# A change to a kernel

A Trainium2 kernel in Tile. Each change is traced through the code before it is run; then its result is given, and at the end why.

## The inputs

From the reference program:

~~~python
D_MODEL = 1024
BATCH = 1
SEQ = 512
DEPTH = 1
MEM_LEN = 256
HG_HEADS = 4
HG_KEY_DIM = 128
HG_VAL_DIM = 128
HG_KW = HG_HEADS * HG_KEY_DIM
HG_VW = HG_HEADS * HG_VAL_DIM
HG_CHUNK = 64
ATT_Q_HEADS = 8
ATT_KV_HEADS = 2
ATT_GROUP = ATT_Q_HEADS // ATT_KV_HEADS
ATT_HEAD_DIM = 64
ATT_QW = ATT_Q_HEADS * ATT_HEAD_DIM
ATT_KVW = ATT_KV_HEADS * ATT_HEAD_DIM
WINDOW = 128
ATT_BLOCK = 128
ROPE_THETA = 500000.0
ROT_DIM = ATT_HEAD_DIM // 4
MEM_HEADS = 4
MEM_HEAD_DIM = D_MODEL // MEM_HEADS
D_FF = 2816
CONV_WIDTH = 3
NORM_EPS = 1e-6
IN_SPLITS = (HG_KW, HG_KW, HG_KW, HG_VW, HG_VW, ATT_QW, ATT_KVW, ATT_KVW, D_MODEL, D_MODEL)
IN_COLS = sum(IN_SPLITS)
SPLIT_IDX = [int(c) for c in np.cumsum(IN_SPLITS)[:-1]]
DEPTH_2 = 2
N_EVEN = (DEPTH_2 + 1) // 2
N_ODD = DEPTH_2 // 2
POOL_WINDOWS = (2, 4, 8, 16)
POOL_GROUPS = len(POOL_WINDOWS)
POOL_DIM = D_MODEL // 2
POOL_GROUP_DIM = POOL_DIM // POOL_GROUPS
MLA_HEADS = 8
QK_NOPE_DIM = D_MODEL // 16
Q_BLOCK = 128
def setup_inputs(seed=0):
    out = dict(first_inputs(seed))
    for name, value in second_inputs(seed + 1).items():
        if name != "x":
            out[name + "_2"] = value
    return out
def setup_inputs(seed=0):
    import zlib
    import numpy as np
    out = dict(_drawn_inputs(seed))
    spreads = {}
    factors = {'norm_mix': 3.517,
     'hg_norm': 5.359,
     'attn_sink': 64.0,
     'norm_mem': 8.0,
     'norm_mem_kv': 8.0,
     'norm_ffn': 2.682,
     'conv_b': 7.71,
     'a_q_a_norm_2': 8.0,
     'a_kv_a_norm_2': 5.766,
     'a_q_head_norm_2': 8.0,
     'a_k_head_norm_2': 8.0,
     'ffn2_norm_2': 7.688,
     'a_pool_scale_2': 7.448}
    for name, (base, spread) in spreads.items():
        noise = np.random.default_rng([zlib.crc32(name.encode()), seed]).standard_normal(out[name].shape)
        drawn = base * np.exp(spread * noise) if base else spread * noise
        out[name] = __import__('jax').numpy.asarray(drawn.astype(out[name].dtype))
    for name, factor in factors.items():
        out[name] = (out[name] * factor).astype(out[name].dtype)
    return out
~~~

## The kernel

This version passes the check below. Parts that the changes do not touch are left out, as marked.

~~~python
from contextlib import ExitStack
import numpy as np
import concourse.bass as bass
import concourse.tile as tile
from concourse import mybir
from concourse._compat import with_exitstack
F32 = mybir.dt.float32
F32R = mybir.dt.float32r
U8 = mybir.dt.uint8
I32 = mybir.dt.int32
AF = mybir.ActivationFunctionType
ALU = mybir.AluOpType
AX = mybir.AxisListType
S = 512
D = 1024
M = 256
NF = 22
HF = NF // 2
EPS = 1e-6
BIG = 3.0e38
TINY = 2.0 ** -60
LEVELS = (32, 16, 8, 4, 2, 1)
PCOLS = {}
# ... lines 24 to 33 left out
NPAR = _n
CCOLS = {}
# ... lines 36 to 39 left out
NCST = _n
NMSK = 32 * 5
def ts(i, n=128):
    return slice(i * n, (i + 1) * n)
@with_exitstack
def two_blocks(ctx: ExitStack, tc: tile.TileContext, a: dict, out: bass.AP, upto=99):
    nc = tc.nc
    one = ctx.enter_context(tc.tile_pool(name="one", bufs=1))
    wp = ctx.enter_context(tc.tile_pool(name="wp", bufs=3))
    tp = ctx.enter_context(tc.tile_pool(name="tp", bufs=3))
    phase = [one]
    def slot(tag, shape=(128, 512), dt=F32, pool=None):
        return (pool or one).tile(list(shape), dt, tag=tag, name=tag)
    def mslot(i):
        return phase[0].tile([128, 520], F32, tag=f"s{i}", name=f"s{i}")
    def tmp(n=512, dt=F32):
        return tp.tile([128, 520], dt, tag="tmp", name="tmp")[:, :n]
    def ctmp(n=512):
        return phase[0].tile([128, 512], F32, tag="ctmp", name="ctmp", bufs=3)[:, :n]
    pcount = [0]
    banks = [None, 0]
    def set_banks(**bufs):
        if banks[0] is not None:
            banks[0].__exit__(None, None, None)
        banks[0] = tc.tile_pool(name="pp", bufs=1, space=bass.MemoryType.PSUM, reuse_waits="tile")
        banks[1] = banks[0].__enter__()
        banks.append(bufs)
    ctx.callback(lambda: banks[0].__exit__(None, None, None))
    def bank(tag):
        bufs = banks[-1]
        tag = tag if tag in bufs else "pc" if "pc" in bufs else "pg"
        return banks[1].tile([128, 512], F32, tag=tag, name=tag, bufs=bufs[tag])
    def psum():
        return bank("pg")
    def cpsum():
        return bank("pc")
    def npsum():
        return bank("pn")
    def opsum():
        return bank("po")
    par = one.tile([128, NPAR], F32, name="par")
    cst = one.tile([128, NCST], F32, name="cst")
    msk = one.tile([128, NMSK], U8, name="msk")
    nc.sync.dma_start(par, a["par"])
    x = [one.tile([128, 512], F32, name=f"x{c}") for c in range(8)]
    def P(name, i, n=1):
        o = PCOLS[name] + i
        return par[:, o:o + n]
    def C(name, n, i=0):
        o = CCOLS[name] + i
        return cst[:, o:o + n]
    ident = C("ident", 128)
    ones = C("ones", 128)
    extra = [None, 0]
    def weights(src, n, view=None):
# ... lines 95 to 99 left out
        wr = pool.tile([128, 1024], F32, tag="wr" + sfx, name="wr", bufs=bufs + (sfx == ""))
        wh = pool.tile([128, 1024], F32R, tag="wh" + sfx, name="wh", bufs=bufs)
        wl = pool.tile([128, 1024], F32R, tag="wl" + sfx, name="wl", bufs=bufs)
        nc.sync.dma_start(wr[:, :n] if view is None else view(wr[:, :n]), src)
        nc.scalar.copy(wh[:, :n], wr[:, :n])
        nc.vector.tensor_tensor(wl[:, :n], wr[:, :n], wh[:, :n].bitcast(F32), ALU.subtract)
        return wh, wl
    def mm3(ps, lh, ll, rh, rl, first, last):
        nc.tensor.matmul(ps, lh, rh, start=first, stop=False)
        nc.tensor.matmul(ps, lh, rl, start=False, stop=False)
        nc.tensor.matmul(ps, ll, rh, start=False, stop=last)
    def split(src, ht, lt):
        nc.scalar.copy(ht, src)
        nc.vector.tensor_tensor(lt, src, ht.bitcast(F32), ALU.subtract)
    def split_g(src, g, ht, lt):
        nc.scalar.activation(ht, src, AF.Copy, scale=g)
        nc.vector.scalar_tensor_tensor(lt, src, g, ht.bitcast(F32), ALU.mult, ALU.subtract)
    def unit(w, n, kc, cols=128):
        return weights(w[n], kc * cols, lambda t: t.rearrange("p (k m) -> p k m", k=kc))
    def project(w, n, kc, ah, al, ps=None, cols=128, w0=None):
        wh, wl = unit(w, n, kc, cols) if w0 is None else w0
        ps = psum() if ps is None else ps
        for k in range(kc):
            mm3(ps, wh[:, ts(k, cols)], wl[:, ts(k, cols)], ah[k], al[k], k == 0, k == kc - 1)
        return ps
    def project2(w, n, kc, ah, al):
        wh, wl = weights(w[n:n + 2].rearrange("n p k m -> p n k m"), 2 * kc * 128,
                         lambda t: t.rearrange("p (n k m) -> p n k m", n=2, k=kc))
        res = []
        for j in range(2):
            ps = psum()
            for k in range(kc):
                o = ts(j * kc + k)
                mm3(ps, wh[:, o], wl[:, o], ah[k], al[k], k == 0, k == kc - 1)
            res.append(ps)
        return res
    class Acc:
        def __init__(self, tag):
            self.t = (phase[0] if tag == "acc2" else one).tile([128, 512], F32, tag=tag, name=tag, bufs=1)
            self.n = 0
        def add(self, src, scale=1.0, last=False, n=512, eng=None):
            if self.n == 0:
                nc.scalar.activation(self.t[:, :n], src, AF.Square, scale=scale)
            else:
                q = tmp(n)
                nc.scalar.activation(q, src, AF.Square, scale=scale)
                (nc.vector if last else eng or nc.gpsimd).tensor_tensor(self.t[:, :n], self.t[:, :n], q, ALU.add)
            self.n += 1
    def keep(n=4):
        keep.i = (keep.i + 1) % 8
        return one.tile([128, 8], F32, tag=f"kp{keep.i}", name="kp")[:, :n]
    keep.i = 0
    def small(n=8):
        return tp.tile([128, 16], F32, tag="sm", name="sm", bufs=12)[:, :n]
    mhalf = one.tile([128, 8], F32, name="mhalf")
    nc.vector.memset(mhalf, -0.5)
    def colsum(src, nt=4, rows=128, ps=None, o=0):
        r = rows if isinstance(rows, slice) else slice(0, rows)
        ps = npsum() if ps is None else ps
        for i in range(nt):
            nc.tensor.matmul(ps[:, o + i:o + i + 1], src[r, ts(i)], ones[r, 0:1], start=True, stop=True)
        return ps
    def rsqrt(ms, n):
        r = keep(n)
        nc.gpsimd.tensor_tensor(r, ms, mhalf[:, :n], ALU.pow)
        return r
    def rstd(src, width, nt=4, rows=128):
        ps = colsum(src, nt, rows)
        ms = small(nt)
        nc.vector.tensor_scalar(ms, ps[:, :nt], 1.0 / width, EPS, ALU.mult, ALU.add)
        return rsqrt(ms, nt)
    def spread_ps(col, nt=4):
        ps = npsum()
        for i in range(nt):
            nc.tensor.matmul(ps[:, ts(i)], col[:, i:i + 1].to_broadcast([128, 128]), ident, start=True, stop=True)
        return ps
    def spread(col, nt=4, tag="rb"):
        ps = spread_ps(col, nt)
        pool, bufs = (one, 2) if tag == "rb" else (phase[0], 1)
        rb = pool.tile([128, 512], F32, tag=tag, name=tag, bufs=bufs)[:, :nt * 128]
        nc.scalar.copy(rb, ps[:, :nt * 128])
        return rb
    xh = [None] * 8
    xl = [None] * 8
    def xtiles(c):
        xh[c] = slot(f"xh{c}", dt=F32R)
        xl[c] = slot(f"xl{c}", dt=F32R)
    class Prep:
        def __init__(self, gain, i0=0):
            self.gain, self.i0 = gain, i0
            self.acc = Acc("acc")
        def operand(self, c):
            xtiles(c)
            split_g(x[c], P(self.gain, self.i0 + c), xh[c], xl[c])
        def __call__(self, c):
            self.operand(c)
            self.acc.add(x[c], last=c == 7)
        def finish_col(self):
            self.col = rstd(self.acc.t, D)
        def finish_row(self):
            self.rb = spread(self.col)
    def hslot(i):
        return slot(f"hh{i}", dt=F32R), slot(f"hl{i}", dt=F32R)
    def residual(ps, c, rb=None, f=1.0):
        if rb is None:
            nc.vector.tensor_tensor(x[c], x[c], ps, ALU.add)
        else:
            t = tmp()
            nc.vector.scalar_tensor_tensor(t, ps, f, rb, ALU.mult, ALU.mult)
            nc.vector.tensor_tensor(x[c], x[c], t, ALU.add)
    def ffn(prep, gate, up, goff, uoff, wd, factor, nxt, conv=False):
        for half in range(2):
            hh, hl = [], []
            for j in range(HF):
                n = half * HF + j
                pg = project(gate, goff + n, 8, xh, xl)
                if n == 0:
                    prep.finish_col()
                pu = project(up, uoff + n, 8, xh, xl)
                if n == 0:
                    prep.finish_row()
                rb = prep.rb
                if conv:
                    g = tmp(514)
                    nc.gpsimd.memset(g[:, 0:1], 0.0)
                    nc.gpsimd.memset(g[:, 513:514], 0.0)
                    nc.vector.tensor_tensor(g[:, 1:513], pg, rb, ALU.mult)
                    y = ctmp()
                    nc.scalar.activation(y, g[:, 0:512], AF.Identity, scale=P("conv_w", n), bias=P("conv_b", n))
                    for k in (1, 2):
                        nc.vector.scalar_tensor_tensor(
                            y, g[:, k:k + 512], P("conv_w", 22 * k + n), y, ALU.mult, ALU.add)
                else:
                    y = ctmp()
                    nc.vector.tensor_tensor(y, pg, rb, ALU.mult)
                nc.scalar.activation(y, y, AF.Silu)
                nc.vector.tensor_tensor(y, y, pu, ALU.mult)
                h, l = hslot((half * HF + j) % 12)
                split(y, h, l)
                hh.append(h)
                hl.append(l)
            for c in range(8):
                ps = psum()
                for k0, k1 in ((0, 6), (6, HF)):
                    kk = half * HF
                    wh, wl = weights(wd[c][:, kk + k0:kk + k1], (k1 - k0) * 128,
                                     lambda t: t.rearrange("p (k m) -> p k m", m=128))
                    for k in range(k0, k1):
                        mm3(ps, wh[:, ts(k - k0)], wl[:, ts(k - k0)], hh[k], hl[k], k == 0, k == HF - 1)
                residual(ps, c, prep.rb, factor)
                if half == 1:
                    nxt(c)
    def dump():
        for c in range(8):
            nc.sync.dma_start(out[ts(c)], x[c])
    def steps(gen, n):
        for _ in range(n):
            if next(gen, gen) is gen:
                return
    mixers = tc.tile_pool(name="mix", bufs=1)
    phase[0] = mixers.__enter__()
    set_banks(pg=3, pc=4, po=1)
    QR, FZF, FZB, GR, QA, KA, VA, GTR, GTA = 0, 4, 8, 12, 16, 20, 21, 22, 30
    win = a["w_in"]
    nc.sync.dma_start(x[0], a["x"][ts(0)])
    w_ka = unit(win, KA, 8)
    for c in range(1, 4):
        nc.sync.dma_start(x[c], a["x"][ts(c)])
    w_va = unit(win, VA, 8)
    for c in range(4, 8):
        nc.sync.dma_start(x[c], a["x"][ts(c)])
    nc.sync.dma_start(cst, a["cst"])
    posi = slot("hh0", dt=I32)
    nc.sync.dma_start(posi, bass.AP(a["positions"].tensor, 0, [[0, 128], [1, 512]]))
    nc.scalar.copy(small(8), mhalf)
    prep = Prep("norm_mix")
    for c in range(8):
        prep.operand(c)
    for c in range(8):
        prep.acc.add(x[c], eng=nc.vector)
    ps_ka = project(win, KA, 8, xh, xl, w0=w_ka)
    prep.finish_col()
    ps_va = project(win, VA, 8, xh, xl, w0=w_va)
    prep.finish_row()
    rb, rcol = prep.rb, prep.col
    cos, sin = slot("hl6"), slot("hl7")
    ang, kq, ta = ctmp(), ctmp(), ctmp()
    nc.vector.tensor_copy(ang, posi)
    nc.vector.tensor_scalar(ang, ang, C("invf", 1), None, ALU.mult)
    nc.vector.tensor_scalar(kq, ang, float(1.0 / (2 * np.pi)), 12582912.0, ALU.mult, ALU.add)
    nc.vector.tensor_scalar(kq, kq, -12582912.0, None, ALU.add)
    c1, c2 = 6.28125, 0.0019340515136718750
    for cc in (c1, c2, float(2 * np.pi - c1 - c2)):
        nc.vector.scalar_tensor_tensor(ang, kq, -cc, ang, ALU.mult, ALU.add)
    pi32 = float(np.float32(3.1415925))
    nc.vector.tensor_scalar(ang, ang, pi32, -pi32, ALU.min, ALU.max)
    nc.scalar.activation(ta, ang, AF.Abs)
    nc.vector.tensor_scalar(ta, ta, -1.0, float(np.pi / 2), ALU.mult, ALU.add)
    nc.scalar.activation(sin, ang, AF.Sin)
    nc.scalar.activation(cos, ta, AF.Sin)
    nc.vector.tensor_scalar(sin, sin, C("sgn", 1), None, ALU.mult)
    lbt = one.tile([128, 32], F32, name="lbt")
    lb, fa, fb = lbt[:, 0:8], lbt[:, 8:16], lbt[:, 16:24]
    for d in range(2):
        l0, l1 = P("lower_bounds", 8 * d, 4), P("lower_bounds", 8 * d + 4, 4)
        mx, e0, e1 = small(4), small(4), small(4)
        nc.vector.tensor_tensor(mx, l0, l1, ALU.max)
        nc.vector.tensor_tensor(e0, l0, mx, ALU.subtract)
        nc.vector.tensor_tensor(e1, l1, mx, ALU.subtract)
        nc.scalar.activation(e0, e0, AF.Exp)
        nc.scalar.activation(e1, e1, AF.Exp)
        nc.vector.tensor_tensor(e1, e1, e0, ALU.add)
        nc.vector.reciprocal(e1, e1)
        nc.vector.tensor_tensor(lb[:, ts(d, 4)], e0, e1, ALU.mult)
    nc.vector.tensor_scalar(fa, lb, -0.5, 0.5, ALU.mult, ALU.add)
    nc.vector.tensor_tensor(fb, lb, fa, ALU.add)
    tinyc = one.tile([128, 1], F32, name="tinyc")
    nc.vector.memset(tinyc, TINY)
    nsink = one.tile([128, 8], F32, name="nsink")
    nc.vector.tensor_scalar(nsink, P("attn_sink", 0, 8), -1.0, None, ALU.mult)
    scan = phase[0].tile([128, 520], F32, name="scan")
    nc.gpsimd.memset(scan, 1.0)
    nc.gpsimd.memset(scan.rearrange("p (c i) -> p c i", i=65)[:, :, 0:1], 0.0)
    SWAP = [(i + 8) % 16 if i < 16 else i for i in range(32)]
    def rotated(ps, dst):
        t, u = tmp(), tmp()
        nc.vector.tensor_tensor(t, ps, rb, ALU.mult)
        nc.vector.stream_shuffle(u, t, SWAP)
        nc.gpsimd.tensor_tensor(t, t, cos, ALU.mult)
        nc.vector.tensor_tensor(u, u, sin, ALU.mult)
        nc.vector.tensor_tensor(dst, t, u, ALU.add)
    va = slot("hl5")
    ka = slot("hl4", dt=F32R)
    kt = ctmp()
    rotated(ps_ka, kt)
    nc.scalar.copy(ka, kt)
    vt = tmp()
    nc.vector.tensor_tensor(vt, ps_va, rb, ALU.mult)
    ps = opsum()
    for i in range(4):
        nc.tensor.transpose(ps[:, ts(i)], vt[:, ts(i)], ident)
    nc.scalar.copy(va, ps)
    qa = []
    for c in range(4):
        t, h, l = tmp(), slot(f"hl{c}", dt=F32R), slot(f"hh{8 + c}", dt=F32R)
        rotated(project(win, QA + c, 8, xh, xl), t)
        split(t, h, l)
        qa.append((h, l))
    kal = slot("hl6", dt=F32R)
    nc.vector.tensor_tensor(kal, kt, ka.bitcast(F32), ALU.subtract)
    mskf = ctmp(NMSK)
    nc.sync.dma_start(mskf, a["msk"])
    nc.vector.tensor_copy(msk, mskf)
    def gla_proj(h):
        b = h % 2
        q = mslot(b)[:, :512]
        t, u = tmp(), tmp()
        nc.vector.tensor_tensor(t, project(win, QR + h, 8, xh, xl), rb, ALU.mult)
        nc.scalar.activation(u, t, AF.Tanh, scale=0.5)
        nc.vector.scalar_tensor_tensor(q, u, 1.0, t, ALU.add, ALU.mult)
        nc.vector.tensor_scalar(q, q, float(0.5 * 128 ** -0.5), None, ALU.mult)
        res = [q]
        yield
        for d, z in ((0, FZF), (1, FZB)):
            t = tmp()
            nc.vector.tensor_tensor(t, project(win, z + h, 8, xh, xl), rb, ALU.mult)
            nc.scalar.activation(t, t, AF.Tanh, scale=0.5)
            i = 4 * d + h
            nc.vector.tensor_scalar(t, t, fa[:, i:i + 1], fb[:, i:i + 1], ALU.mult, ALU.add)
            k = mslot(2 + 2 * d + b)[:, :512]
            nc.vector.tensor_scalar(k, t, -1.0, 1.0, ALU.mult, ALU.add)
            cc = mslot(6 + 2 * d + b)
            cv = cc.rearrange("p (c i) -> p c i", i=65)
            nc.gpsimd.memset(cv[:, :, 0:1], 0.0)
            nc.scalar.activation(cv[:, :, 1:65], t.rearrange("p (c i) -> p c i", i=64), AF.Ln, bias=tinyc)
            nc.vector.tensor_tensor_scan(cc, scan, cc, 0.0, ALU.mult, ALU.add)
            res += [k, cv]
            if d == 1:
                heads[h] = res
            yield
    heads = {}
    def gx(dt=F32):
        return phase[0].tile([128, 512], dt, tag="gx", name="gx", bufs=4)
    def gla_core(h):
        q, kf, cf, kb, cb = heads[h]
        incf, incb = cf[:, :, 1:65], cb[:, :, 0:64]
        s4 = phase[0].tile([128, 2560], F32, tag="big", name="big")
        sd = s4.rearrange("p (a b) -> p a b", b=640)[:, :, 0:128]
        sb = phase[0].tile([128, 128], F32, tag="sb", name="sb", bufs=2)
        sb3 = sb.rearrange("p (a b) -> p a b", b=32)
        def blocks(lt, rt):
            ps = cpsum()
            for i in range(4):
                for j in range(4):
                    o = ts(4 * i + j, 32)
                    nc.tensor.matmul(ps[ts(j, 32), ts(i, 32)], lt[:, o], rt[:, o], start=True, stop=True)
            return ps[:, 0:128]
        ks = ctmp()
        nc.gpsimd.tensor_tensor(ks, kf, kb, ALU.add)
        nc.scalar.copy(sb, blocks(q, ks))
        yield
        for li, m in enumerate(LEVELS):
            nb = 32 // m
            sh = [128, 8, nb, m]
            ka_, qa_ = gx(), gx()
            half = lambda t, s: t.rearrange("p (c b t j) -> p c b t j", c=8, t=2, j=m)[:, :, :, s, :]
            flat = lambda t, s: t.rearrange("p (b t j) -> p b t j", t=2, j=m)[:, :, s, :]
            inner = lambda t, s: t.rearrange("p c (b t j) -> p c b t j", t=2, j=m)[:, :, :, s, :]
            bdf, bdb = [c[:, :, 0:64].rearrange("p c (b j) -> p c b j", j=2 * m)[:, :, :, m:m + 1].to_broadcast(sh)
                        for c in (cf, cb)]
            nc.gpsimd.tensor_tensor(half(ka_, 0), bdf, inner(incf, 0), ALU.subtract)
            nc.gpsimd.tensor_tensor(half(qa_, 1), inner(incf, 1), bdf, ALU.subtract)
            nc.gpsimd.tensor_tensor(half(ka_, 1), inner(incb, 1), bdb, ALU.subtract)
            nc.gpsimd.tensor_tensor(half(qa_, 0), bdb, inner(incb, 0), ALU.subtract)
            nc.scalar.activation(ka_, ka_, AF.Exp)
            nc.scalar.activation(qa_, qa_, AF.Exp)
# ... lines 416 to 418 left out
            if m == 32:
                ps = cpsum()
                for i in range(4):
                    for g in range(4):
                        r, cl = ts(4 * i + g, 32), ts(4 * i + (g ^ 1), 32)
                        nc.tensor.matmul(ps[ts(g, 32), ts(i, 32)], ka_[:, r], qa_[:, cl], start=True, stop=True)
                for g in range(4):
                    nc.scalar.copy(sd[ts(g, 32), :, ts(g ^ 1, 32)],
                                   ps[ts(g, 32), 0:128].rearrange("p (a b) -> p a b", b=32))
            else:
                mk = msk[:, ts(li - 1, 32)].unsqueeze(1).to_broadcast([128, 4, 32])
                nc.vector.copy_predicated(sb3, mk, blocks(ka_, qa_).rearrange("p (a b) -> p a b", b=32))
            yield
        v3 = lambda t: t.rearrange("p (c i) -> p c i", i=64)
        side = []
        exs = []
        for d, k, cv, inc in ((0, kf, cf, incf), (1, kb, cb, incb)):
            ex = phase[0].tile([128, 16], F32, tag="ex", name="ex", bufs=2)
            nc.gpsimd.memset(ex, 0.0)
            t1 = cv[:, :, 64]
            nc.vector.tensor_copy(ex[:, 0:8:4], t1[:, 1:8:4])
# ... lines 440 to 448 left out
            nc.scalar.activation(v3(ea), inc, AF.Exp)
            nc.gpsimd.tensor_tensor(v3(eb), cv[:, :, 64:65].to_broadcast([128, 8, 64]), inc, ALU.subtract)
            nc.scalar.activation(eb, eb, AF.Exp)
            qc, kc = (ea, eb) if d == 0 else (eb, ea)
            nc.vector.tensor_tensor(qc, qc, q, ALU.mult)
            nc.vector.tensor_tensor(kc, kc, k, ALU.mult)
            side.append((kc, qc))
            exs.append(ex)
            yield
        ps = cpsum()
        for i in range(4):
            for d in range(2):
                kc, qc = side[d]
                r, cl = (0, 64) if d == 0 else (64, 0)
                nc.tensor.matmul(ps[r:r + 64, ts(i, 64)], kc[:, i * 128 + r:i * 128 + r + 64],
                                 qc[:, i * 128 + cl:i * 128 + cl + 64], start=True, stop=True)
        for r, cl in ((0, 64), (64, 0)):
            nc.scalar.copy(sd[r:r + 64, :, cl:cl + 64], ps[r:r + 64, 0:256].rearrange("p (a b) -> p a b", b=64))
        yield
        for w, eo in ((128, 0), (256, 8)):
            nb = 512 // (2 * w)
            nbank = 1 if w == 128 else 2
            v4 = lambda t: t.rearrange("p (b t c i) -> p b t c i", b=nb, t=2, i=64)
            pss = [None, None]
            if w == 128:
                pss = [cpsum()] * 2
            for d in range(2):
                kc, qc = side[d]
                first, second = (kc, qc) if d == 0 else (qc, kc)
                xx = ctmp()
                ev = exs[d][:, eo:eo + 8].rearrange("p (b t c) -> p b t c", b=nb, t=2).unsqueeze(4)
                for s, srcs in ((0, first), (1, second)):
# ... lines 481 to 484 left out
                if w == 128:
                    for bb in range(2):
                        ko, qo = (2 * bb, 2 * bb + 1) if d == 0 else (2 * bb + 1, 2 * bb)
                        nc.tensor.matmul(pss[0][:, ts(2 * bb + d)], xx[:, ts(ko)], xx[:, ts(qo)],
                                         start=True, stop=True)
                else:
                    ps = cpsum()
                    ko, qo = (0, 1) if d == 0 else (1, 0)
                    for r in range(2):
                        nc.tensor.matmul(ps[:, ts(r, 256)], xx[:, ts(2 * ko + r)], xx[:, ts(qo, 256)],
                                         start=True, stop=True)
                    o = 2 * ko * 512 + qo * 256
                    nc.scalar.copy(bass.AP(s4.tensor, s4.offset + o, [s4.ap[0], [512, 2], [1, 256]]),
                                   ps.rearrange("p (a b) -> p a b", b=256))
            if w == 128:
                nc.scalar.copy(bass.AP(s4.tensor, s4.offset + 128, [s4.ap[0], [1280, 2], [384, 2], [1, 128]]),
                               pss[0].rearrange("p (a d b) -> p a d b", a=2, d=2))
            yield
        for j in range(4):
            nc.scalar.copy(sd[ts(j, 32), :, ts(j, 32)], sb[ts(j, 32)].rearrange("p (a b) -> p a b", b=32))
        po = cpsum()
        for i in range(4):
            nc.tensor.matmul(po, vr[i][:, ts(h)], s4[:, ts(i, 512)], start=i == 0, stop=i == 3)
        sq = ctmp()
        nc.scalar.activation(sq, po, AF.Square)
        nc.vector.scalar_tensor_tensor(gs[h], po, P("hg_norm", h), gs[h], ALU.mult, ALU.mult)
        rc = rstd(sq, 128)
        yield
        pr = spread_ps(rc)
        nc.vector.scalar_tensor_tensor(gs[h], gs[h], 0.5, pr, ALU.mult, ALU.mult)
        yield
    def softmax_tail(p, offs, den, extra=None):
        rd = small(4)
        if extra is not None:
            nc.vector.tensor_tensor(den, den, extra, ALU.add)
        nc.vector.reciprocal(rd, den)
        for i in range(4):
            o0, o1 = offs[i], offs[i + 1]
            nc.vector.tensor_scalar(p[:, o0:o1], p[:, o0:o1], rd[:, i:i + 1], None, ALU.mult)
    def ptile():
        return phase[0].tile([128, 1280], F32, tag="p", name="p", bufs=2)
    def hcols(n=4):
        return [phase[0].tile([128, 4], F32, tag="hc", name="hc", bufs=8) for _ in range(n)]
    woffs = (0, 256, 640, 1024, 1280)
    def window():
        for c in range(4):
            pts = []
            for half in range(2):
                hd = c + 4 * half
                rows = ts(half, 64)
                p = ptile()
                nm, mx, den, es = hcols(4)
                for i in range(4):
                    lo, hi = max(0, i - 1), min(4, i + 2)
                    n = (hi - lo) * 128
                    sc = cpsum()
                    o = slice(lo * 128, hi * 128)
                    mm3(sc[:, :n], *[t[rows, ts(i)] for t in qa[c]], ka[rows, o], kal[rows, o], True, True)
                    if i in (1, 2):
                        sv = sc[:, :512].rearrange("p (a b) -> p a b", b=256)[:, :, 0:128]
                        mv = C("wm", 256).rearrange("p (a b) -> p a b", b=128)
                    else:
                        sv = sc[:, 128:256] if i == 0 else sc[:, 0:128]
                        mv = C("wm", 128, 128) if i == 0 else C("wm", 128)
                    nc.vector.tensor_tensor(sv, sv, mv, ALU.min)
                    nc.vector.tensor_reduce(mx[:, i:i + 1], sc[:, :n], AX.X, ALU.max)
                    nc.vector.tensor_scalar(nm[:, i:i + 1], mx[:, i:i + 1], -0.125, nsink[:, hd:hd + 1],
                                            ALU.mult, ALU.min)
                    nc.scalar.activation(p[:, woffs[i]:woffs[i] + n], sc[:, :n], AF.Exp, bias=nm[:, i:i + 1],
                                         scale=0.125, accum_out=den[:, i:i + 1])
                    yield
                nc.scalar.activation(es, nm, AF.Exp, bias=P("attn_sink", hd))
                softmax_tail(p, woffs, den, es)
                pts.append(p)
            po = opsum()
            for i in range(4):
                lo, hi = max(0, i - 1), min(4, i + 2)
                n = (hi - lo) * 128
                pbs = []
                for p in pts:
                    pt = cpsum()
                    for j in range(hi - lo):
                        nc.tensor.transpose(pt[:, ts(j)], p[:, woffs[i] + j * 128:woffs[i] + j * 128 + 128], ident)
                    pb = ctmp()
                    nc.scalar.copy(pb[:, :n], pt[:, :n])
                    pbs.append(pb)
                yield
                for j in range(hi - lo):
                    for half in range(2):
                        o = (lo + j) * 128 + 64 * half
                        nc.tensor.matmul(po[ts(half, 64), ts(i)], va[:, o:o + 64], pbs[half][:, ts(j)],
                                         start=j == 0, stop=j == hi - lo - 1)
            t = slot(f"hh{8 + c}")
            nc.scalar.copy(t, po)
            oa.append(t)
            yield
    oa, sgr, sga, gs = [], [], [], []
    def gate(c, base, dst, tag):
        t = slot(tag)
        nc.vector.tensor_tensor(t, project(win, base + c, 8, xh, xl), rb, ALU.mult)
        nc.scalar.activation(t, t, AF.Tanh, scale=0.5)
        dst.append(t)
    def swish2(c):
        t, u = slot(f"hl{8 + c}"), tmp()
        nc.vector.tensor_tensor(t, project(win, GR + c, 8, xh, xl), rb, ALU.mult)
        nc.scalar.activation(u, t, AF.Tanh, scale=0.5)
        nc.vector.scalar_tensor_tensor(t, u, 1.0, t, ALU.add, ALU.mult)
        gs.append(t)
    wgen = window()
    vps = [psum(), psum(), psum(), opsum()]
    for k2 in range(4):
        wh, wl = weights(a["w_in_v"][0][:, 2 * k2:2 * k2 + 2], 1024, lambda t: t.rearrange("p (k m) -> p k m", m=512))
        for kk in range(2):
            k = 2 * k2 + kk
            for i in range(4):
                nc.tensor.matmul(vps[i], xh[k][:, ts(i)], wh[:, ts(kk, 512)], start=k == 0, stop=False)
                nc.tensor.matmul(vps[i], xl[k][:, ts(i)], wh[:, ts(kk, 512)], start=False, stop=False)
                nc.tensor.matmul(vps[i], xh[k][:, ts(i)], wl[:, ts(kk, 512)], start=False, stop=k == 7)
    vr = []
    for i in range(4):
        v = mslot(10 + i)[:, :512]
        nc.scalar.activation(v, vps[i], AF.Copy, scale=rcol[:, i:i + 1])
        vr.append(v)
    pg = gla_proj(0)
    for _ in range(3):
        steps(pg, 1)
        steps(wgen, 4)
    def fillers():
        for h in range(4):
            swish2(h)
            yield
            if h < 3:
                g = gla_proj(h + 1)
                for _ in range(3):
                    steps(g, 1)
                    yield
            if h < 2:
                for c in range(4):
                    gate(4 * h + c, GTR, sgr, f"hh{4 * h + c}")
                    yield
        for c in range(8):
            gate(c, GTA, sga, f"hl{c}")
            yield
    def cores():
        for h in range(4):
            yield from gla_core(h)
    fill, core = fillers(), cores()
    next(fill)
    for n in range(40):
        steps(core, 2)
        if n < 19:
            steps(wgen, 4)
        if n == 19:
            steps(wgen, 99)
        steps(fill, 1)
    yh, yl = [], []
    for c, t in enumerate(oa):
        h, l = slot(f"xh{c}", dt=F32R), slot(f"xl{c}", dt=F32R)
        split(t, h, l)
        yh.append(h)
        yl.append(l)
    for c in range(0, 8, 2):
        for j, ps in enumerate(project2(a["w_br_att"], c, 4, yh[:4], yl[:4])):
            nc.vector.scalar_tensor_tensor(sga[c + j], sga[c + j], 1.0, ps, ALU.add, ALU.mult)
    for c, t in enumerate(gs):
        h, l = slot(f"xh{4 + c}", dt=F32R), slot(f"xl{4 + c}", dt=F32R)
        split(t, h, l)
        yh.append(h)
        yl.append(l)
    kmh, kml = [], []
    macc = Acc("acc2")
    for c2 in range(4):
        t = mslot(c2)[:, :512]
        nc.sync.dma_start(t.rearrange("p (k m) -> p k m", k=2),
                          a["mem"][c2 * 256:(c2 + 1) * 256].rearrange("(k p) m -> p k m", p=128))
        h, l = hslot(8 + c2)
        for j in range(2):
            c = 2 * c2 + j
            o = ts(j, 256)
            split_g(t[:, o], P("norm_mem_kv", c), h[:, o], l[:, o])
            macc.add(t[:, o], n=256, last=c == 7)
            kmh.append(h[:, o])
            kml.append(l[:, o])
    mh, ml = [], []
    for c in range(0, 8, 2):
        for j, ps in enumerate(project2(a["w_br_rec"], c, 4, yh[4:], yl[4:])):
            t = sgr[c + j]
            nc.vector.scalar_tensor_tensor(t, t, 1.0, ps, ALU.add, ALU.mult)
            nc.gpsimd.tensor_tensor(t, t, sga[c + j], ALU.add)
            u = tmp()
            nc.scalar.activation(u, t, AF.Copy, scale=0.5)
            h, l = hslot(c + j)
            split(u, h, l)
            mh.append(h)
            ml.append(l)
    prep = Prep("norm_mem")
    for c in range(8):
        if c == 0:
            kcol = rstd(macc.t, D, nt=2)
        if c == 2:
            krb = spread(kcol, nt=2, tag="rb2")
        residual(project(a["w_mix_out"], c, 8, mh, ml), c)
        prep(c)
    if upto == 1:
        dump()
        mixers.__exit__(None, None, None)
        return
    def rslot(i):
        return phase[0].tile([128, 520], F32R, tag=f"s{i}", name=f"s{i}")[:, :512]
    km = []
    for c in range(8):
        if c % 2 == 0:
            kh, kl = rslot(4 + c // 2), slot(f"hl{c}", dt=F32R)
        ps = psum()
        project(a["w_mem_k"], c, 8, kmh, kml, ps=ps[:, :256])
        t, o = tmp(256), ts(c % 2, 256)
        nc.vector.tensor_tensor(t, ps[:, :256], krb, ALU.mult)
        split(t, kh[:, o], kl[:, o])
        km.append((kh[:, o], kl[:, o]))
    vm = [[None, None], [None, None]]
    vml = phase[0].tile([128, 2560], F32R, tag="big", name="big")
    def mem_values(nn):
        vps = [psum() for _ in range(2)]
        for k2 in range(4):
            wh, wl = weights(a["w_mem_v"][nn][:, 2 * k2:2 * k2 + 2], 1024,
                             lambda t: t.rearrange("p (k m) -> p k m", m=512))
            for kk in range(2):
                k = 2 * k2 + kk
                for i in range(2):
                    nc.tensor.matmul(vps[i], kmh[k][:, ts(i)], wh[:, ts(kk, 512)], start=k == 0, stop=False)
                    nc.tensor.matmul(vps[i], kml[k][:, ts(i)], wh[:, ts(kk, 512)], start=False, stop=False)
                    nc.tensor.matmul(vps[i], kmh[k][:, ts(i)], wl[:, ts(kk, 512)], start=False, stop=k == 7)
            if k2 < 3:
                yield
        for i in range(2):
            vh, vl = rslot(8 + 2 * nn + i), vml[:, ts(2 * nn + i, 512)]
            split_g(vps[i], kcol[:, i:i + 1], vh, vl)
            vm[nn][i] = (vh, vl)
        yield
    moffs = (0, 256, 512, 768, 1024)
    oh, ol, qm = [], [], []
    def mem_q(c):
        t, h, l = tmp(), rslot(c % 4), slot(f"hh{c}", dt=F32R)
        nc.vector.tensor_tensor(t, project(a["w_mem_q"], c, 8, xh, xl), prep.rb, ALU.mult)
        split(t, h, l)
        qm.append((h, l))
    def mem_head(hd):
        p = ptile()
        nm, den = hcols(2)
        for i in range(4):
            sc = cpsum()
            for j in range(2):
                h, l = qm[2 * hd + j]
                mm3(sc[:, :256], h[:, ts(i)], l[:, ts(i)], *km[2 * hd + j], j == 0, j == 1)
            nc.vector.tensor_reduce(nm[:, i:i + 1], sc[:, :256], AX.X, ALU.max)
            nc.vector.tensor_scalar(nm[:, i:i + 1], nm[:, i:i + 1], -0.0625, None, ALU.mult)
            nc.scalar.activation(p[:, ts(i, 256)], sc[:, :256], AF.Exp, bias=nm[:, i:i + 1], scale=0.0625,
                                 accum_out=den[:, i:i + 1])
            if i % 2:
                yield
        softmax_tail(p, moffs, den)
        yield
        pts = []
        for mt in range(2):
            pt = cpsum()
            for i in range(4):
                nc.tensor.transpose(pt[:, ts(i)], p[:, i * 256 + mt * 128:i * 256 + mt * 128 + 128], ident)
            pb = gx(F32R), gx(F32R)
            split(pt, *pb)
            pts.append(pb)
            yield
        for j in range(2):
            col = hd * 256 + j * 128
            po = cpsum()
            for mt in range(2):
                mm3(po, *[v[:, ts(col % 512 // 128)] for v in vm[col // 512][mt]], *pts[mt], mt == 0, mt == 1)
            h, l = hslot(2 * hd + j)
            split(po, h, l)
            oh.append(h)
            ol.append(l)
            yield
    prep.finish_col()
    steps(mem_values(0), 99)
    prep.finish_row()
    mem_q(0)
    mem_q(1)
    def fillers():
        for c in range(2, 5):
            mem_q(c)
            yield
        g = mem_values(1)
        for _ in range(2):
            steps(g, 2)
            yield
        for c in range(5, 8):
            mem_q(c)
            yield
    fill = fillers()
    for hd in range(4):
        g = mem_head(hd)
        while True:
            if next(g, g) is g:
                break
            if next(g, g) is g:
                break
            steps(fill, 1)
    prep = Prep("norm_ffn")
    for c in range(8):
        residual(project(a["w_mem_o"], c, 8, oh, ol), c)
        prep(c)
    if upto == 2:
# ... lines 796 to 799 left out
    class Prep2(Prep):
        def __init__(self):
            self.acc = Acc("acc")
            self.acc2 = Acc("acc2")
            self.gg = one.tile([128, 8], F32, name="gg")
            nc.vector.tensor_tensor(self.gg, P("final_norm", 0, 8), P("ffn1_norm_2", 0, 8), ALU.mult)
        def __call__(self, c):
            xtiles(c)
            split_g(x[c], self.gg[:, c:c + 1], xh[c], xl[c])
            self.acc.add(x[c], last=c == 7)
            self.acc2.add(x[c], scale=P("final_norm", c), last=c == 7)
        def finish_col(self):
            self.r1 = r1 = rstd(self.acc.t, D)
            ps = colsum(self.acc2.t)
            ms = small(4)
            nc.vector.tensor_tensor(ms, r1, r1, ALU.mult)
            nc.vector.tensor_tensor(ms, ms, ps[:, :4], ALU.mult)
            nc.vector.tensor_scalar(ms, ms, 1.0 / D, EPS, ALU.mult, ALU.add)
            self.col = keep(4)
            nc.vector.tensor_tensor(self.col, r1, rsqrt(ms, 4), ALU.mult)
        def finish_row(self):
            self.rb = spread(self.col)
            rb1 = spread(self.r1, tag="rb2")
            for c in range(8):
                nc.vector.scalar_tensor_tensor(x[c], x[c], P("final_norm", c), rb1, ALU.mult, ALU.mult)
    def network():
        pool = tc.tile_pool(name="net", bufs=1, reuse_waits="tile")
        phase[0] = extra[0] = pool.__enter__()
        set_banks(pg=7, pn=1)
        return pool
    def network_end(pool):
        pool.__exit__(None, None, None)
        extra[0] = None
# ... lines 833 to 849 left out
    mixers = tc.tile_pool(name="mix2", bufs=1, reuse_waits="tile")
    phase[0] = mixers.__enter__()
    set_banks(pg=2, pc=4, pn=1, po=1)
    zw = a["a_w_in_2"]
    tq, tk, tk2 = mslot(0)[:, :512], mslot(1)[:, :512], mslot(2)[:, :512]
    nc.sync.dma_start(tq, a["rot_q"])
    nc.sync.dma_start(tk[64:128], a["rot_k"][:, 0:512])
    nc.sync.dma_start(tk2[64:128], a["rot_k"][:, 512:1024])
    def latent(n0, nch, gname, tags, accname):
        hs, ls = [], []
        acc = Acc(accname)
        for c in range(nch):
            ps = project(zw, n0 + c, 8, xh, xl)
            h = slot(tags[2 * c], dt=F32R, pool=None if tags[2 * c][0] == "h" else phase[0])
            l = slot(tags[2 * c + 1], dt=F32R, pool=None if tags[2 * c][0] == "h" else phase[0])
            split_g(ps, P(gname, c), h, l)
            acc.add(ps, last=True)
            hs.append(h)
            ls.append(l)
        return hs, ls, acc
    def lat_col(acc, width):
        ps = colsum(acc.t)
        ms = small(4)
        nc.vector.tensor_tensor(ms, r1sq, ps[:, :4], ALU.mult)
        nc.vector.tensor_scalar(ms, ms, 1.0 / width, EPS, ALU.mult, ALU.add)
        c = keep(4)
        nc.vector.tensor_tensor(c, r1, rsqrt(ms, 4), ALU.mult)
        return c
# ... lines 878 to 884 left out
    kvcol = lat_col(kvacc, 256)
    kps = project(a["a_w_rope_2"], 0, 8, xh, xl)
    kvb = spread(kvcol, tag="rb2")
    kr0, ksq, kr = mslot(3)[:, :512], mslot(4)[:, :512], mslot(5)[:, :512]
    up = slice(64, 128)
    nc.vector.tensor_tensor(kr0[up], kps[up], prep.rb[up], ALU.mult)
# ... lines 891 to 901 left out
    wh, wl = weights(a["a_w_kv_v_2"][0], 1024, lambda t: t.rearrange("p (k m) -> p k m", m=512))
    vv = []
    for i in range(4):
        ps = psum()
        for k in range(2):
            mm3(ps, kvh[k][:, ts(i)], kvl[k][:, ts(i)], wh[:, ts(k, 512)], wl[:, ts(k, 512)], k == 0, k == 1)
        v = mslot(6 + i)[:, :512]
        nc.scalar.activation(v, ps, AF.Copy, scale=kvcol[:, i:i + 1])
        vv.append(v)
# ... lines 911 to 935 left out
    qt, kt, qs, sqs = {}, {}, {}, {}
    def q_proj(hd):
        ps = psum()
        project(a["a_w_q_up_2"], hd, 3, qh_, ql_, ps=ps)
        sq = gx()
        nc.scalar.activation(sq[0:96], ps[0:96], AF.Square)
        t = mslot((1, 2, 3)[hd % 3])[:, :512]
        nc.vector.scalar_tensor_tensor(t, ps, P("qh", 0), tq, ALU.mult, ALU.mult)
        qt[hd], sqs[hd] = t, [sq]
    def k_proj(pr):
        ps = project(a["a_w_kv_k_2"], pr, 2, kvh, kvl)
        for half in range(2):
            hd = 2 * pr + half
            t = mslot((11, 12, 13, 14)[hd % 4])[:, :512]
            nc.vector.tensor_tensor(t[0:64], ps[ts(half, 64)], kvb[ts(half, 64)], ALU.mult)
            sq = gx()
            nc.scalar.activation(sq[0:64], t[0:64], AF.Square)
            kt[hd] = t
            sqs[hd, 1] = sq
    def norm_col(hd):
        pc = colsum(sqs[hd][0], rows=96)
        colsum(sqs[hd, 1], rows=64, ps=pc, o=4)
        ms = small(8)
        nc.vector.tensor_tensor(ms[:, 0:4], qcol2, pc[:, 0:4], ALU.mult)
        nc.vector.tensor_tensor(ms[:, 4:8], pc[:, 4:8], krs, ALU.add)
        nc.vector.tensor_scalar(ms, ms, 1.0 / 96, EPS, ALU.mult, ALU.add)
        rr = phase[0].tile([128, 8], F32, tag="rr", name="rr", bufs=4)
        nc.gpsimd.tensor_tensor(rr, ms, mhalf[:, :8], ALU.pow)
        qs[hd] = rr
    def norm_row(hd):
        rr = qs[hd]
        c = phase[0].tile([128, 4], F32, tag="qs", name="qs", bufs=4)
        nc.vector.tensor_tensor(c, rr[:, 0:4], qcol, ALU.mult)
        nc.vector.tensor_scalar(c, c, float(96 ** -0.5), None, ALU.mult)
        qs[hd] = c
        pk = spread_ps(rr[:, 4:8])
        t = kt[hd]
        nc.vector.scalar_tensor_tensor(t[0:64], t[0:64], P("kh", 0)[0:64], pk[0:64], ALU.mult, ALU.mult)
        nc.vector.tensor_tensor(t[up], kr[up], pk[up], ALU.mult)
    ath, atl = [None] * 8, [None] * 8
    soft = {}
    def score(hd, i):
        if hd not in soft:
            soft[hd] = (phase[0].tile([128, 1280], F32, tag="p", name="p", bufs=3), *hcols(2))
        p, nm, den = soft[hd]
        n = (i + 1) * 128
        sc = cpsum()
        nc.tensor.matmul(sc[:, :n], qt[hd][:, ts(i)], kt[hd][:, :n], start=True, stop=True)
        nc.vector.tensor_tensor(sc[:, ts(i)], sc[:, ts(i)], C("wm", 128, 128), ALU.min)
        nc.vector.tensor_reduce(nm[:, i:i + 1], sc[:, :n], AX.X, ALU.max)
        nc.vector.tensor_scalar(nm[:, i:i + 1], nm[:, i:i + 1], qs[hd][:, i:i + 1], -1.0, ALU.mult, ALU.mult)
        nc.scalar.activation(p[:, coffs[i]:coffs[i] + n], sc[:, :n], AF.Exp, bias=nm[:, i:i + 1],
                             scale=qs[hd][:, i:i + 1], accum_out=den[:, i:i + 1])
# ... lines 989 to 992 left out
        po, pbs = pos[pr], []
        for half in range(2):
# ... lines 995 to 1001 left out
        for half in range(2):
# ... lines 1003 to 1008 left out
    def pool_out(g):
        wph, wpl = weights(a["a_w_pool_2"][:, g], 128)
        ps = psum()
        mm3(ps, wph[:, :128], wpl[:, :128], *pool_in[g], True, True)
        ath[g], atl[g] = hslot(g)
        split_g(ps, P("a_pool_scale_2", g), ath[g], atl[g])
# ... lines 1015 to 1094 left out
        pb = project(cw, c, 8, xh, xl)
# ... lines 1096 to 1105 left out
    def last(c):
        nc.sync.dma_start(out[ts(c)], x[c])
    ffn(prep, a["ffn2_w_gate_2"], a["ffn2_w_up_2"], NF, NF, a["ffn2_w_down_2"][1], 0.5, last)
    network_end(net)
def _fm(w):
    k, n = w.shape
    return np.ascontiguousarray(w.reshape(k // 128, 128, n // 128, 128).transpose(2, 1, 0, 3))
def _mv(w):
    k, n = w.shape
    return np.ascontiguousarray(w.reshape(k // 128, 128, n // 512, 512).transpose(2, 1, 0, 3))
# ... lines 1116 to 1118 left out
    def put(name, v):
        v = np.asarray(v, f)
        cst[:, CCOLS[name]:CCOLS[name] + v.shape[1]] = v
# ... lines 1122 to 1151 left out
    def put(name, v):
        v = v.reshape(-1, 128).T
        par[:, PCOLS[name]:PCOLS[name] + v.shape[1]] = v
# ... lines 1155 to 1196 left out
def kernel(**inputs):
    import concourse.bacc as bacc
    from concourse.bass_utils import run_bass_kernel_spmd
    arrays = _layout(inputs)
    nc = bacc.Bacc("TRN2", target_bir_lowering=False, num_devices=1, dynamic_dma_scratch_size=1024)
    aps = {k: nc.dram_tensor(f"in_{k}", v.shape, mybir.dt.from_np(v.dtype), kind="ExternalInput").ap()
           for k, v in arrays.items()}
    out = nc.dram_tensor("out_x", (D, S), F32, kind="ExternalOutput").ap()
    with tile.TileContext(nc) as tc:
        two_blocks(tc, aps, out)
    res = run_bass_kernel_spmd(nc, [{f"in_{k}": v for k, v in arrays.items()}], core_ids=[0])
    return np.ascontiguousarray(res.results[0]["out_x"].T)[None]
~~~

## The check

Each version is built for the chip and then run in the instruction-level simulator with its race detector on. The run must end, and the outputs must be finite and agree with the reference within bounds. A version can fail by a data race, a semaphore race, a deadlock, NaN or inf, wrong values, a read of memory that it has not written, or a refusal by the build. The simulator fills memory that was never written with NaN and refuses most reads of bytes that still belong to an earlier tile. Tile gives a tile its slot at its first write; tiles of one tag take their slots in the order in which the code first writes them, while other ready work may be reordered; a deadlock over slots is found when the kernel is built. The race detector takes semaphore waits and drains, with what follows from them, as order. Queue order serves between TensorE's matmuls and transposes, except in the row-tile case below; on another engine it does not order a compute instruction's write after an earlier compute instruction's read, whatever the distance. It also counts as data races, when nothing orders them, two engines on one PSUM bank and 32-partition quadrant, reads included; two matmuls from different row tiles of one tiling mode into one bank and quadrant; and two Pool instructions in which different Q7 cores both read or both write the same 16 partitions, the cores being counted from each operand's start partition. A wait on an engine's compute instruction covers its earlier compute instructions. Most reads of SBUF or PSUM bytes last written under another tensor's name are refused, padding included.

## Change 1, to the kernel above

~~~diff
--- before.py
+++ after.py
@@ -330,23 +330,19 @@
         nc.vector.tensor_tensor(dst, t, u, ALU.add)
     va = slot("hl5")
     ka = slot("hl4", dt=F32R)
-    kt = ctmp()
-    rotated(ps_ka, kt)
-    nc.scalar.copy(ka, kt)
+    rt = mslot(9)[:, :512]
+    rotated(ps_ka, rt)
+    qa = [(rt, ka, "hl6")]
     vt = tmp()
     nc.vector.tensor_tensor(vt, ps_va, rb, ALU.mult)
     ps = opsum()
     for i in range(4):
         nc.tensor.transpose(ps[:, ts(i)], vt[:, ts(i)], ident)
     nc.scalar.copy(va, ps)
-    qa = []
     for c in range(4):
-        t, h, l = tmp(), slot(f"hl{c}", dt=F32R), slot(f"hh{8 + c}", dt=F32R)
-        rotated(project(win, QA + c, 8, xh, xl), t)
-        split(t, h, l)
-        qa.append((h, l))
-    kal = slot("hl6", dt=F32R)
-    nc.vector.tensor_tensor(kal, kt, ka.bitcast(F32), ALU.subtract)
+        rt = mslot(2 * c + 1)[:, :512]
+        rotated(project(win, QA + c, 8, xh, xl), rt)
+        qa.append((rt, slot(f"hl{c}", dt=F32R), f"hh{8 + c}"))
     mskf = ctmp(NMSK)
     nc.sync.dma_start(mskf, a["msk"])
     nc.vector.tensor_copy(msk, mskf)
@@ -557,23 +553,29 @@
                 softmax_tail(p, woffs, den, es)
                 pts.append(p)
             po = opsum()
-            for i in range(4):
+            def values(i, pbs):
                 lo, hi = max(0, i - 1), min(4, i + 2)
-                n = (hi - lo) * 128
-                pbs = []
-                for p in pts:
-                    pt = cpsum()
-                    for j in range(hi - lo):
-                        nc.tensor.transpose(pt[:, ts(j)], p[:, woffs[i] + j * 128:woffs[i] + j * 128 + 128], ident)
-                    pb = ctmp()
-                    nc.scalar.copy(pb[:, :n], pt[:, :n])
-                    pbs.append(pb)
-                yield
                 for j in range(hi - lo):
                     for half in range(2):
                         o = (lo + j) * 128 + 64 * half
                         nc.tensor.matmul(po[ts(half, 64), ts(i)], va[:, o:o + 64], pbs[half][:, ts(j)],
                                          start=j == 0, stop=j == hi - lo - 1)
+            prev = None
+            for i in range(4):
+                n = min(4, i + 2) - max(0, i - 1)
+                pbs = []
+                for half, p in enumerate(pts):
+                    pt = cpsum()
+                    for j in range(n):
+                        nc.tensor.transpose(pt[:, ts(j)], p[:, woffs[i] + j * 128:woffs[i] + j * 128 + 128], ident)
+                    pb = slot(f"hh{4 + i % 2 * 2 + half}")
+                    nc.scalar.copy(pb[:, :n * 128], pt[:, :n * 128])
+                    pbs.append(pb)
+                if prev is not None:
+                    values(*prev)
+                prev = i, pbs
+                yield
+            values(*prev)
             t = slot(f"hh{8 + c}")
             nc.scalar.copy(t, po)
             oa.append(t)
@@ -605,6 +607,10 @@
         v = mslot(10 + i)[:, :512]
         nc.scalar.activation(v, vps[i], AF.Copy, scale=rcol[:, i:i + 1])
         vr.append(v)
+    for i, (rt, h, tag) in enumerate(qa):
+        qa[i] = h, slot(tag, dt=F32R)
+        split(rt, *qa[i])
+    ka, kal = qa.pop(0)
     pg = gla_proj(0)
     for _ in range(3):
         steps(pg, 1)
@@ -633,7 +639,7 @@
     for n in range(40):
         steps(core, 2)
         if n < 19:
-            steps(wgen, 4)
+            steps(wgen, 5)
         if n == 19:
             steps(wgen, 99)
         steps(fill, 1)
@@ -670,11 +676,10 @@
         for j, ps in enumerate(project2(a["w_br_rec"], c, 4, yh[4:], yl[4:])):
             t = sgr[c + j]
             nc.vector.scalar_tensor_tensor(t, t, 1.0, ps, ALU.add, ALU.mult)
-            nc.gpsimd.tensor_tensor(t, t, sga[c + j], ALU.add)
             u = tmp()
-            nc.scalar.activation(u, t, AF.Copy, scale=0.5)
+            (nc.vector if c == 6 else nc.gpsimd).tensor_tensor(u, t, sga[c + j], ALU.add)
             h, l = hslot(c + j)
-            split(u, h, l)
+            split_g(u, 0.5, h, l)
             mh.append(h)
             ml.append(l)
     prep = Prep("norm_mem")
~~~

### Trace

1. The hunks, in order.
   - (a) Rotated K goes to `mslot(9)` and rotated Q to `mslot(2 * c + 1)` (tags s9, s1, s3, s5, s7). The splits into `hl*`, `hh8..11` and `hl6` no longer follow here.
   - (b) In `window`, the transposed probabilities move from `ctmp()` to `slot(f"hh{4 + i % 2 * 2 + half}")` (hh4 to hh7), and `values` runs one trip late into `po`.
   - (c) The splits now stand after `vr`; then `ka, kal = qa.pop(0)`.
   - (d) `steps(wgen, 4)` in the 40-trip loop becomes 5.
   - (e) In the recurrent branch, the sum goes to `u` on Pool, or Vector for c == 6, and `split_g(u, 0.5, h, l)` replaces the scaled copy and split.

2. Hunk (a), tags. Are s1, s3, s5, s7, s9 in use by another tile while the rotated values live? `gla_proj(h)` with b = 0 takes s0, s2, s4, s6, s8 (`mslot(b)`, `2 + 2*d + b`, `6 + 2*d + b`). With b = 1 it takes s1, s3, s5, s7, s9. `vr` takes s10 to s13. The first b = 1 use is `gla_proj(1)`, inside `fillers`, which is coded after the split loop. Each tag's first-write order is therefore `rt`, then the head-1 tile. The head-1 write waits for the release of `rt`, whose readers are the two split instructions. Those depend on nothing from head 1, so no cycle forms.

3. Hunk (a), contents. `rotated(ps, dst)` ends with `nc.vector.tensor_tensor(dst, t, u, ALU.add)`, writing all 512 columns of `rt`. The split reads exactly `[:, :512]` of the same tile, so the 8 padding columns of the 520 are not read. All operands are SBUF tiles starting at partition 0.

4. Hunk (c), names. `qa` holds five entries: K with tag hl6, then Q with hh8 to hh11. The loop replaces each by a pair (high, low) and splits into it. For entry 0, high is `ka` (hl4) and low is a new hl6 tile. After `qa.pop(0)`, `qa[0]` to `qa[3]` are the four Q pairs, as `window` indexes with `qa[c]`. Could `window` read `ka` or `kal` unbound? `wgen = window()` only creates the generator; the first step is `steps(wgen, 4)`, below the pop. The names are bound by then.

5. Hunk (c), slots. hl6 held `cos`, and the new low part of K takes it afterwards. `cos` is last read in the fourth Q `rotated`, coded before the split loop, so its release precedes the first write of `kal`. hl4 is requested early but first written by the split; no other hl4 tile lies between. hl0 to hl3 and hh8 to hh11 likewise receive their first tile here. `posi` used hh0 only. The V matmuls between use pg and po banks, all of whose earlier readers (rotations, `vt` multiply, `va` copy) are coded before.

6. Hunk (b), first trips. For c = 0, i = 0: n = 2, writes hh4 and hh5, 256 columns each, no `values`. i = 1: n = 3, writes hh6 and hh7, then `values(0)` reads hh4 and hh5 columns 0 to 255, exactly what was written. i = 2: n = 3, hh4 and hh5 must be reused; their readers, `values(0)`, stand before in the code, so the scalar copies wait on finished matmuls. i = 3: n = 2, hh6 and hh7 reused after `values(1)`; then `values(2)`. After the loop, `values(3)`. For the next c, i = 0 takes hh4 after `values(2)` and i = 1 takes hh6 after `values(3)`. No reuse depends on a later instruction.

7. Late binding in `values`: it reads `po` from `window`'s frame. All four calls for one c come before the next `po = opsum()`, so each lands in the right bank. `lo`, `hi` and `half` are local; `half` in the outer enumeration selects tags only.

8. PSUM order. Each pt bank is filled by PE and copied by Scalar before the yield, so no pc slot is held across a yield. The single po slot is held from `values(0)` to `nc.scalar.copy(t, po)`, and the only other earlier user in this phase, `vps[3]`, is read by `vr`'s activation beforehand. Within one i, j still starts with `j == 0` in both column halves; later columns open after earlier ones finish. A `start` clears bits over the bank and written quadrants, as the Trainium skill's PSUM page says, but finished groups are not added to again, so their data survives. The contraction is over 128 rows, so no row tiles are mixed here.

9. Do hh4 to hh7 collide with `gate`? For h = 1, `gate(4 * h + c, GTR, sgr, f"hh{4 * h + c}")` keeps hh4 to hh7 alive until the recurrent branch; a later window tile of that tag would put a wait cycle into the build.
   Window yields per c: 8 scores + 4 + 1 = 13, so 52 in all. Twelve are taken before the loop. At 5 per trip, n = 0 takes 13 to 17, n = 3 takes 28 to 32, n = 7 takes 48 to 52. The last hh6/hh7 write is step 51, the last read step 52, both at n = 7.
   Fillers: `next(fill)` is swish 0; n = 0 to 2 head 1; n = 3 to 6 gates hh0 to hh3; n = 7 swish 1; n = 8 to 10 head 2; n = 11 to 14 gates hh4 to hh7. Window use ends four trips before. The gate's Vector write waits for the release of the last pb tile.

10. Hunk (d), other tags. `oa` takes hh8 + c after the scores of c have read the low Q part, in code order. The hl gates start at n = 20, long after `va` and `qa` are done. The extra step at n = 19 finds the generator exhausted, and `steps` returns.

11. Hunk (e). `t = sgr[c + j]` sits in hh{c+j}, `sga[c + j]` in hl{c+j}, and `h, l` are new tiles of those tags. Is h written while the add still reads `t`? The add writes `u`, and both writes of `split_g` read `u`, hence follow the add; the tag release asks the same. `u` is a three-deep `tmp` with 512 columns written and 512 read. The Pool add touches SBUF only, as does the Vector form.

12. Values in (e). Before: h from 0.5·(t + sga), l the remainder. Now `activation(ht, u, Copy, scale=0.5)` and `(u * 0.5) - h` give the same numbers, halving being exact. The scalars are float immediates in both instructions. For c == 6, Vector adds after its own write of `t`; Tile tracks that read-after-write.

13. Space: hh4 to hh7 and s1 to s9 already exist at these sizes, so no tag grows. The left-out lines of `gla_core` and `weights` touch none of the changed names visibly.

14. Weighing: no fault was found. The riskiest new access is the pb tile in hh4 to hh7 against the gates kept there; the count of 52 yields ending at n = 7, before n = 11, closes it. The forecast is a pass.

Verdict before the run: it passes the check (chance of passing: 90 in 100).

### Result

The version passed the check.

## Why change 1 passed

A near version deadlocked:

~~~text
DeadlockException: Deadlock detected!
Tile hh0_3869 (needed by I-3871, InstActivation from kernel.py::115) is waiting for a slot of tag 'hh0' (without tag= or offset=, a tile's tag is its name) of pool 'one' (bufs=1); all of that tag's slots are held by hh0_1432.
Tile hh1_3875 (needed by I-3877, InstActivation from kernel.py::115) is waiting for a slot of tag 'hh1' (without tag= or offset=, a tile's tag is its name) of pool 'one' (bufs=1); all of that tag's slots are held by hh1_1540.
[cut]
~~~

From that version to this one (the hunks that bear on the fault; 6 others are left out):

~~~diff
--- before.py
+++ after.py
@@ -671,7 +677,8 @@
             t = sgr[c + j]
             nc.vector.scalar_tensor_tensor(t, t, 1.0, ps, ALU.add, ALU.mult)
-            (nc.vector if c == 6 else nc.gpsimd).tensor_tensor(t, t, sga[c + j], ALU.add)
+            u = tmp()
+            (nc.vector if c == 6 else nc.gpsimd).tensor_tensor(u, t, sga[c + j], ALU.add)
             h, l = hslot(c + j)
-            split_g(t, 0.5, h, l)
+            split_g(u, 0.5, h, l)
             mh.append(h)
             ml.append(l)
~~~

The easiest place to break is the recurrent branch. There `t = sgr[c + j]` lives in tag `hh{c+j}` of pool `one` with one slot, and `hslot(c + j)` asks for a new tile of that same tag. The new tile gets its slot at its first write, the activation in `split_g`, so the old `t` must be released first. In the passing version the last reader of `t` is the add that writes `u = tmp()`, and `split_g(u, 0.5, h, l)` reads `u`, not `t`. The old tile is free before `h` is written.

The near version added back into `t` and called `split_g(t, 0.5, h, l)`. Its activation reads the tile in `hh0` while needing slot `hh0` for its output, and the next subtraction in `split_g` reads `t` as well. The release of `t` depends on instructions that cannot start without the release.

The message fits: `hh0_3869`, needed by an `InstActivation`, waits while `hh0_1432` (likely `sgr[0]`) holds the only slot, and `hh1` follows for j = 1. The rule is a slot rule: one slot, given at first write, freed after all accessors. That there is one slot, given at first write, comes from the task's statement and the message. The build stopped there, so nothing reached a chip.

Window tiles in `hh4` to `hh7` are also safe: their last read is in trip 7, and the gates of those tags start in trip 11.

The trace in hindsight. The forecast was right. Step 11 decided it: it asked whether `h` is written while `t` is still read, and closed it with `u`, the line whose absence deadlocked the near version. Step 14 ranks the `hh4` to `hh7` tiles as riskiest instead.

Step 8 is false in "the only other earlier user in this phase, `vps[3]`": the `va` transposes also take `opsum()`, and `nc.scalar.copy(va, ps)` reads that bank before `vps[3]` is filled. The conclusion stands.

Step 9 recounts correctly: 13 yields per c, 52 in all, 12 before the loop, ending in trip 7. The pass settles that the slots and the `po` sequence are accepted. Step 13 left the unseen lines of `gla_core` and `weights` aside.

To carry over. When an instruction writes a new tile of a one-slot tag, check that neither it nor a later instruction that depends on it reads the old tile of that tag; here an intermediate in another tag takes over the last read.
